# A change to a kernel

A Trainium2 kernel in Tile for eight cores. Each change is traced through the code before it is run; then its result is given, and at the end why.

## The inputs

From the reference program:

~~~python
D_MODEL = 1024
BATCH = 1
SEQ = 256
DEPTH = 1
HEAD_DIM = 64
N_HEADS_SWA = 8
N_KV_SWA = 2
GROUP_SWA = N_HEADS_SWA // N_KV_SWA
WINDOW = 128
N_HEADS_MOBA = 8
MOBA_BLOCK = 256
MOBA_TOPK = 3
MOBA_QCHUNK = 16
ROPE_THETA = 10000.0
N_EXPERTS = 32
TOP_K = 4
D_FF = D_MODEL
SWIGLU_LIMIT = 7.0
SWIGLU_ALPHA = 1.702
EXPERT_BLOCK = 256
LN_EPS = 1e-5
DEEPNORM_ALPHA = (2 * DEPTH) ** 0.25
DEEPNORM_BETA = (8 * DEPTH) ** -0.25
W_Q_SWA = N_HEADS_SWA * HEAD_DIM
W_KV_SWA = N_KV_SWA * HEAD_DIM
W_MOBA = N_HEADS_MOBA * HEAD_DIM
MIX_WIDTH = W_Q_SWA + W_MOBA
IN_WIDTH = W_Q_SWA + 2 * W_KV_SWA + 3 * W_MOBA
SPLITS = (W_Q_SWA, W_Q_SWA + W_KV_SWA, W_Q_SWA + 2 * W_KV_SWA,
          W_Q_SWA + 2 * W_KV_SWA + W_MOBA, W_Q_SWA + 2 * W_KV_SWA + 2 * W_MOBA)
kernel_name = 'hymba_style_swa_sink_moba_moe_deepnorm'
_drawn_inputs = setup_float32
def setup_float32(seed: int = 0) -> dict:
    key = jax.random.key(0)
    ks = jax.random.split(key, 16)
    f32 = jnp.float32
    def nrm(k, shape, scale):
        return scale * jax.random.normal(k, shape, f32)
    x = jax.random.normal(ks[0], (BATCH, SEQ, D_MODEL), f32)
    col_scale = jnp.concatenate([
        jnp.ones((W_Q_SWA + W_KV_SWA,), f32), jnp.full((W_KV_SWA,), DEEPNORM_BETA, f32),
        jnp.ones((2 * W_MOBA,), f32), jnp.full((W_MOBA,), DEEPNORM_BETA, f32)])
    w_in = nrm(ks[1], (DEPTH, D_MODEL, IN_WIDTH), D_MODEL ** -0.5) * col_scale
    b_in = nrm(ks[2], (DEPTH, IN_WIDTH), 0.02)
    sinks = nrm(ks[3], (DEPTH, N_HEADS_SWA), 1.0)
    w_out = nrm(ks[4], (DEPTH, MIX_WIDTH, D_MODEL), MIX_WIDTH ** -0.5 * DEEPNORM_BETA)
    b_out = nrm(ks[5], (DEPTH, D_MODEL), 0.02)
    ln1_g = 1.0 + nrm(ks[6], (DEPTH, D_MODEL), 0.02)
    ln1_b = nrm(ks[7], (DEPTH, D_MODEL), 0.02)
    w_router = nrm(ks[8], (DEPTH, D_MODEL, N_EXPERTS), D_MODEL ** -0.5)
    b_router = nrm(ks[9], (DEPTH, N_EXPERTS), 0.01)
    w1 = nrm(ks[10], (DEPTH, N_EXPERTS, D_MODEL, 2 * D_FF), D_MODEL ** -0.5 * DEEPNORM_BETA)
    b1 = nrm(ks[11], (DEPTH, N_EXPERTS, 2 * D_FF), 0.02)
    w2 = nrm(ks[12], (DEPTH, N_EXPERTS, D_FF, D_MODEL), D_FF ** -0.5 * DEEPNORM_BETA)
    b2 = nrm(ks[13], (DEPTH, N_EXPERTS, D_MODEL), 0.02)
    ln2_g = 1.0 + nrm(ks[14], (DEPTH, D_MODEL), 0.02)
    ln2_b = nrm(ks[15], (DEPTH, D_MODEL), 0.02)
    return {'x': x, 'w_in': w_in, 'b_in': b_in, 'sinks': sinks, 'w_out': w_out, 'b_out': b_out,
            'ln1_g': ln1_g, 'ln1_b': ln1_b, 'w_router': w_router, 'b_router': b_router,
            'w1': w1, 'b1': b1, 'w2': w2, 'b2': b2, 'ln2_g': ln2_g, 'ln2_b': ln2_b}
def setup_float32(seed=0):
    import zlib
    import numpy as np
    out = dict(_drawn_inputs(seed))
    spreads = {}
    factors = {'b_in': 4.051,
     'sinks': 8.0,
     'b_out': 2.744,
     'b_router': 6.232,
     'b1': 8.0,
     'b2': 6.227,
     'ln2_g': 2.885,
     'ln2_b': 2.865}
    for name, (base, spread) in spreads.items():
        noise = np.random.default_rng([zlib.crc32(name.encode()), seed]).standard_normal(out[name].shape)
        drawn = base * np.exp(spread * noise) if base else spread * noise
        out[name] = __import__('jax').numpy.asarray(drawn.astype(out[name].dtype))
    for name, factor in factors.items():
        out[name] = (out[name] * factor).astype(out[name].dtype)
    return out
def setup_inputs():
    return {k: jnp.asarray(v).astype(jnp.bfloat16) for k, v in setup_float32(0).items()}
~~~

## The kernel

This version passes the check below.

~~~python
import numpy as np
from concourse import mybir
import concourse.bass as bass
F32 = mybir.dt.float32
BF = mybir.dt.bfloat16
I32 = mybir.dt.int32
AF = mybir.ActivationFunctionType
OP = mybir.AluOpType
AX = mybir.AxisListType
ET = mybir.EngineType
NEG = -1.0e30
ALPHA = 2.0 ** 0.25
EPS = 1e-5
C = 72
CAP = C
FAR = 1000.0
def input_shard_spec():
    ax = ("core_a", "core_b", "hbm")
    return {
        "w1": (None, ax, None, None),
        "w2": (None, ax, None, None),
        "b1": (None, ax, None),
        "b2": (None, ax, None),
    }
def rope_tables():
    inv = 1.0 / (10000.0 ** (np.arange(0, 64, 2, dtype=np.float32) / 64.0))
    ang = np.arange(256, dtype=np.float32)[:, None] * inv[None, :].astype(np.float32)
    tab = np.stack([np.cos(ang), np.sin(ang)], axis=1).astype(np.float32)
    return np.ascontiguousarray(np.concatenate([tab[::16], tab[:16]], axis=1).reshape(16, 128))
def kernel(tc, ins, outs):
    nc = tc.nc
    pe, dve, act, pool, sp = nc.tensor, nc.vector, nc.scalar, nc.gpsimd, nc.sync
    x, w_in, b_in = ins["x"][0], ins["w_in"][0], ins["b_in"]
    w1, w2, b1, b2 = ins["w1"][0], ins["w2"][0], ins["b1"][0], ins["b2"][0]
    w_out = ins["w_out"][0]
    out = outs[0][0]
    SYNC = mybir.DependencyInfo(mybir.DependencyClass.Sync, mybir.DependencyReason.DATA)
    rope_d = nc.inline_tensor(rope_tables(), name="rope_tab")
    with (
        tc.sbuf_pool(name="cst", bufs=1) as cst,
        tc.sbuf_pool(name="wts", bufs=3) as wts,
        tc.psum_pool(name="pbig", bufs=6) as pbig,
        tc.psum_pool(name="psm", bufs=2) as psm,
    ):
        def big(shape, name, dt=F32):
            return pbig.tile(shape, dt, tag="big", name=name)
        def sm(shape, name, dt=F32):
            return psm.tile(shape, dt, tag="sm", name=name)
        recvA = cst.tile([128, 4, 512], BF, name="recvA")
        hall = cst.tile([128, 2, 1024], BF, name="hall")
        gall = cst.tile([128, 2, 32], BF, name="gall")
        fin, recvY = hall, recvA
        rq = hall[:, 0, :].rearrange("p (t s c) -> p t s c", t=2, s=8)
        with tc.collective(
            replica_groups=[list(range(8))],
            shared_outs=[recvA[:], hall[:], gall[:]],
            sems=13,
        ) as cc:
            s_rs1, s_h0, s_h1, s_g = cc.sems[:4]
            s_h, s_y, s_fin, s_q = [s_h0, s_h1], cc.sems[4:7], cc.sems[7:11], cc.sems[11:13]
            att = tc.sbuf_pool(name="att", bufs=1)
            ap = att.__enter__()
            early = tc.manual_schedule(engines={ET.PE, ET.DVE, ET.Activation, ET.Pool})
            early.__enter__()
            x_sb = ap.tile([128, 2, 1024], BF, name="x_sb")
            for t in range(2):
                (sp if t == 0 else act).dma_start(out=x_sb[:, t, :], in_=x[t * 128:(t + 1) * 128, :])
            ropeq = ap.tile([16, 128], F32, name="ropeq")
            act.dma_start(out=ropeq[:], in_=rope_d[:, :])
            wr_b = ap.tile([128, 8, 32], BF, name="wr_b")
            act.dma_start(out=wr_b[:].rearrange("p (c k) e -> p c (k e)", c=4), in_=ins["w_router"][0].rearrange("(c p k) e -> p c (k e)", c=4, k=2))
            sink_r = ap.tile([1, 8], BF, name="sink_r")
            bfull = ap.tile([1, 2304], BF, name="bfull")
            act.dma_start(out=bfull[:], in_=b_in[:, :])
            br_b = ap.tile([1, 32], BF, name="br_b")
            warm = cst.tile([128, 512], BF, name="warm")
            dve.memset(warm[:], 0.0)
            pid, pid_v, pid_g = (e_.partition_id() for e_ in (sp, dve, pool))
            def columns(p):
                return p * 256 + (p + 6) // 8 * 256, 576 + p // 4 * 64 + p // 2 * 160 - p * 64
            w_sb = ap.tile([128, 8, 288], BF, name="w_sb")
            b_sb = ap.tile([1, 288], BF, name="b_sb")
            def w_cols(c0, n, k0, k1):
                return w_in[k0 * 128:k1 * 128, bass.ds(c0, n)].rearrange("(k p) c -> p k c", p=128)
            c0, ckv = columns(pid)
            sp.dma_start(out=w_sb[:, 0:4, 0:256], in_=w_cols(c0, 256, 0, 4))
            sp.dma_start(out=w_sb[:, :, 256:288], in_=w_cols(ckv, 32, 0, 8))
            sp.dma_start(out=w_sb[:, 4:8, 0:256], in_=w_cols(c0, 256, 4, 8))
            cb = cst.tile([128, 2], F32, name="cb")
            dve.memset(cb[:, 0:1], 7.0)
            dve.memset(cb[:, 1:2], 7.0 * 1.702)
            cb2 = cst.tile([128, 1], F32, name="cb2")
            act.activation(cb2[:], cb[:, 0:1], AF.Exp)
            wd = []
            def wdma(out_ap, in_ap):
                d = sp.dma_start(out=out_ap, in_=in_ap)
                back = 4 if len(wd) < 48 else 8
                if len(wd) >= back:
                    tc.add_manual_dep(d.ins, wd[-back].ins.name, SYNC, reason="throttle")
                wd.append(d)
            W1, W2 = [], []
            def w1_parts(e):
                a = wts.tile([128, 8, 2048], BF, tag="w1", name=f"w1_{e}")
                W1.append(a)
                return [(a[:, k, n * 1024:(n + 1) * 1024], w1[e, k * 128:(k + 1) * 128, n * 1024:(n + 1) * 1024]) for k in range(8) for n in range(2)]
            def w2_parts(e, cut, pool_, **kw):
                b = pool_.tile([128, 8, 1024], BF, name=f"w2_{e}", **kw)
                W2.append(b)
                v = w2[e].rearrange("(k p) f -> p k f", p=128)
                if cut == 1:
                    return [(b[:, k, :], v[:, k, :]) for k in range(8)]
                if cut == 2:
                    return [(b[:, k:k + 2, n * 512:(n + 1) * 512], v[:, k:k + 2, n * 512:(n + 1) * 512]) for n in range(2) for k in range(0, 8, 2)]
                parts = [(q, k, k + 4) for q in range(3) for k in (0, 4)] + [(3, 0, 3), (3, 3, 5), (3, 5, 7), (3, 7, 8)]
                return [(b[:, k:k2, q * 256:(q + 1) * 256], v[:, k:k2, q * 256:(q + 1) * 256]) for q, k, k2 in parts]
            def load(parts):
                for o_, i_ in parts:
                    wdma(o_, i_)
            names = ("b_out", "ln1_g", "ln1_b", "ln2_g", "ln2_b")
            wo = ap.tile([128, 1024], BF, name="wo")
            vec4 = ap.tile([4, 5, 256], BF, name="vec4")
            small = [(sink_r[:], ins["sinks"][:, :])]
            small += [(wo[64 * h:64 * h + 64, :], w_out[bass.ds(pid * 64 + 512 * h, 64), :]) for h in range(2)]
            small += [(br_b[:], ins["b_router"][:, :])]
            small += [(vec4[:, n_, :], ins[nm_].rearrange("o (c j) -> (o c) j", c=4)) for n_, nm_ in enumerate(names)]
            b1_32 = ap.tile([32, 256], BF, name="b1_32")
            small += [(b1_32[:], b1.rearrange("e (f m) -> (e f) m", f=8))]
            first = w1_parts(0)
            load(first[0:2])
            for n_, (o_, i_) in enumerate(small):
                sp.dma_start(out=o_, in_=i_)
                load(first[n_ + 2:n_ + 3])
            load(first[len(small) + 2:])
            load(w2_parts(0, 1, wts, tag="w2", bufs=2))
            load(w1_parts(1))
            load(w2_parts(1, 1, wts, tag="w2", bufs=2))
            load(w1_parts(2))
            D = ap.tile([128, 128], F32, name="Dpw")
            pool.iota(D[:], pattern=[[-1, 128]], base=0, channel_multiplier=1, allow_small_or_imprecise_dtypes=True)
            def keep_warm(n, name):
                wp = big([128, 512], name)
                for _ in range(n):
                    pe.matmul(wp[:], lhsT=warm[:, 0:128], rhs=warm[:], start=True, stop=True)
            keep_warm(4, "warm0")
            ident = cst.tile([128, 128], BF, name="ident")
            dve.tensor_scalar(out=ident[:], in0=D[:], scalar1=0.0, scalar2=None, op0=OP.is_equal)
            ones = cst.tile([128, 128], BF, name="ones")
            dve.memset(ones[:], 1.0)
            identf = cst.tile([128, 128], F32, name="identf")
            U = cst.tile([128, 128], BF, name="U")
            dve.tensor_scalar(out=identf[:], in0=D[:], scalar1=0.0, scalar2=None, op0=OP.is_equal)
            dve.tensor_scalar(out=U[:], in0=D[:], scalar1=0.0, scalar2=None, op0=OP.is_lt)
            onesf = cst.tile([1, 128], F32, name="onesf")
            dve.memset(onesf[:], 1.0)
            Dm = ap.tile([128, 16], I32, name="Dm")
            pool.iota(Dm[:], pattern=[[-1, 16]], base=16, channel_multiplier=1)
            D8 = ap.tile([128, 8], I32, name="D8")
            pool.iota(D8[:], pattern=[[-16, 8]], base=0, channel_multiplier=1)
            Dq = ap.tile([4, 2, 4, 16], F32, name="Dq")
            pool.iota(Dq[:], pattern=[[0, 2], [1, 4], [0, 16]], base=0, channel_multiplier=-1, allow_small_or_imprecise_dtypes=True)
            Dg = ap.tile([32, 2, 4, 16], F32, name="Dg")
            pool.iota(Dg[:], pattern=[[-16, 2], [0, 4], [-1, 16]], base=0, channel_multiplier=1, allow_small_or_imprecise_dtypes=True)
            tie = ap.tile([1, 32], F32, name="tie")
            pool.iota(tie[:], pattern=[[1, 32]], base=0, channel_multiplier=0, allow_small_or_imprecise_dtypes=True)
            iotaF = cst.tile([128, C], F32, name="iotaF")
            pool.iota(iotaF[:], pattern=[[1, C]], base=-int(FAR), channel_multiplier=0, allow_small_or_imprecise_dtypes=True)
            Dr = ap.tile([16, 3, 8, 16], F32, name="Dr")
            pool.iota(Dr[:, 0:2], pattern=[[-8, 2], [-1, 8], [0, 16]], base=0, channel_multiplier=1, allow_small_or_imprecise_dtypes=True)
            pool.iota(Dr[:, 2], pattern=[[0, 8], [-1, 16]], base=0, channel_multiplier=1, allow_small_or_imprecise_dtypes=True)
            c0g, ckvg = columns(pid_g)
            pool.tensor_copy(b_sb[:, 0:256], bfull[:, bass.ds(c0g, 256)])
            pool.tensor_copy(b_sb[:, 256:288], bfull[:, bass.ds(ckvg, 32)])
            mask = ap.tile([128, 2, 384], BF, name="mask")
            pool.memset(mask[:], 0.0)
            pool.affine_select(out=mask[:, :, 0:128], in_=mask[:, :, 0:128], pattern=[[0, 2], [-1, 128]], compare_op=OP.is_ge, fill=NEG, base=0, channel_multiplier=1)
            pool.affine_select(out=mask[:, :, 128:384], in_=mask[:, :, 128:384], pattern=[[0, 2], [-1, 256]], compare_op=OP.is_ge, fill=NEG, base=128, channel_multiplier=1)
            pool.affine_select(out=mask[:, 0, 128:384], in_=mask[:, 0, 128:384], pattern=[[1, 256]], compare_op=OP.is_gt, fill=NEG, base=0, channel_multiplier=-1)
            sinkx = ap.tile([1, 1], BF, name="sinkx")
            pool.tensor_copy(sinkx[:], sink_r[:, bass.ds(pid_g, 1)])
            xT = ap.tile([128, 8, 256], BF, name="xT")
            for t in range(2):
                for n in range(2):
                    pt = big([128, 4, 128], f"xTp{t}{n}", BF)
                    for k in range(4):
                        pe.transpose(pt[:, k, :], x_sb[:, t, (4 * n + k) * 128:(4 * n + k + 1) * 128], ident[:])
                    (dve.tensor_copy if n == 0 else act.copy)(xT[:, 4 * n:4 * n + 4, t * 128:(t + 1) * 128], pt[:])
            snd = [ap.tile([128, 8, 64], BF, name=f"snd{t}") for t in range(2)]
            for t in range(2):
                dve.memset(snd[t][:], 0.0)
            keep_warm(1, "warm1")
            selb = cst.tile([128, 240], BF, name="selb")
            dve.memset(selb[:], 0.0)
            dve.tensor_scalar(out=Dm[:], in0=Dm[:], scalar1=15, scalar2=None, op0=OP.bitwise_and)
            dve.tensor_scalar(out=selb[:, 112:128], in0=Dm[:], scalar1=0.0, scalar2=None, op0=OP.is_equal)
            def sel(t, c, m=None):
                o = 112 - 64 * t - 16 * c
                return (selb if m is None else m)[:, o:o + 128]
            dve.tensor_scalar(out=D8[:], in0=D8[:], scalar1=-16, scalar2=None, op0=OP.bitwise_and)
            B8 = ap.tile([128, 8], F32, name="B8")
            dve.tensor_scalar(out=B8[:], in0=D8[:], scalar1=0.0, scalar2=None, op0=OP.is_equal)
            mine = ap.tile([128, 1], F32, name="mine")
            dve.tensor_copy(mine[:], B8[:, bass.ds(pid_v, 1)])
            selx = ap.tile([128, 240], BF, name="selx")
            dve.tensor_scalar(out=selx[:], in0=selb[:], scalar1=mine[:], scalar2=None, op0=OP.mult)
            Q4 = ap.tile([4, 128], BF, name="Q4")
            dve.tensor_scalar(out=Q4[:], in0=Dq[:].rearrange("k t c i -> k (t c i)"), scalar1=0.0, scalar2=None, op0=OP.is_equal)
            tokp = ap.tile([32, 128], BF, name="tokp")
            dve.tensor_scalar(out=tokp[:], in0=Dg[:].rearrange("k t c i -> k (t c i)"), scalar1=0.0, scalar2=None, op0=OP.is_equal)
            G4 = cst.tile([128, 128], F32, name="G4")
            wr = ap.tile([128, 8, 32], F32, name="wr")
            br = ap.tile([1, 32], F32, name="br")
            if CAP < C:
                pool.memset(iotaF[:, CAP:C], 1.0e6)
            dve.tensor_scalar(out=Dr[:], in0=Dr[:], scalar1=0.0, scalar2=None, op0=OP.is_equal)
            par = pid_v % 2
            for t in range(2):
                pj = big([128, 288], f"proj{t}")
                for k in range(8):
                    pe.matmul(pj[:], lhsT=xT[:, k, t * 128:(t + 1) * 128], rhs=w_sb[:, k, :], start=(k == 0), stop=False)
                pe.matmul(pj[:], lhsT=ones[0:1, 0:128], rhs=b_sb[:], start=False, stop=True)
                dve.tensor_copy(snd[t][:, bass.ds(par * 4, 4), :], pj[:, 0:256].rearrange("p (h c) -> p h c", h=4))
                dve.tensor_copy(snd[t][:, bass.ds(4 - par * 4, 4), 0:32], pj[:, 256:288].unsqueeze(1).broadcast_to([128, 4, 32]))
                inc = cc.remote_dma_broadcast_einops(rq[:, t], snd[t][:], remote_sem=s_q[t], rearrange="R p S f -> S p R f")
                cc.wait_inc(s_q[t], inc, acquire=[hall[:, 0, t * 512:(t + 1) * 512]])
            skp = sm([128, 1], "skp")
            pe.matmul(skp[:], lhsT=ones[0:1, 0:128], rhs=sinkx[:], start=True, stop=True)
            rng = [slice(0, 128), slice(128, 384)]
            sc = {}
            for t in range(2):
                for h in range(2):
                    s_ = sc[h, t] = big([128, 128 * (t + 1)], f"sc{h}{t}")
                    pe.matmul(s_[:], lhsT=ident[:], rhs=mask[:, h, rng[t]], start=True, stop=False)
            sink = ap.tile([128, 1], F32, name="sink")
            nsink = ap.tile([128, 1], F32, name="nsink")
            dve.tensor_copy(sink[:], skp[:])
            dve.tensor_scalar(out=nsink[:], in0=skp[:], scalar1=-1.0, scalar2=None, op0=OP.mult)
            rp = sm([128, 3, 2, 32], "rp")
            for t in range(3):
                pe.matmul(rp[:, t].rearrange("p s c -> p (s c)"), lhsT=Dr[:, t].rearrange("k a b -> k (a b)"), rhs=ropeq[:, 0:64] if t < 2 else ropeq[:, 64:128], start=True, stop=True)
            rs = ap.tile([128, 3, 2, 32], F32, name="rs")
            dve.tensor_copy(rs[:], rp[:])
            rope = ap.tile([128, 2, 64], F32, name="rope")
            rm = ap.tile([128, 2, 2, 32], F32, name="rm")
            ro = rope[:].rearrange("p t (s c) -> p t s c", s=2)
            fine = [rs[:, 2, s_].unsqueeze(1).unsqueeze(1).broadcast_to([128, 2, 2, 32]) for s_ in range(2)]
            dve.tensor_tensor(out=ro, in0=rs[:, 0:2], in1=fine[0], op=OP.mult)
            dve.tensor_tensor(out=rm[:], in0=rs[:, 0:2], in1=fine[1], op=OP.mult)
            dve.tensor_tensor(out=ro[:, :, 0], in0=ro[:, :, 0], in1=rm[:, :, 1], op=OP.subtract)
            dve.tensor_tensor(out=ro[:, :, 1], in0=ro[:, :, 1], in1=rm[:, :, 0], op=OP.add)
            qk = ap.tile([128, 2, 4, 64], BF, name="qk")
            v = ap.tile([128, 2, 128], BF, name="v")
            qkT = ap.tile([128, 2, 2, 128], BF, name="qkT")
            A = ap.tile([128, 2, 3, 2, 32], F32, name="ropeA")
            B = ap.tile([128, 2, 3, 2, 32], F32, name="ropeB")
            Ak = ap.tile([128, 2, 2, 32], F32, name="Ak")
            Bk = ap.tile([128, 2, 2, 32], F32, name="Bk")
            rv = rq.rearrange("p t (s b) (d c) -> p t s b d c", b=2, d=2)
            pid_a = act.partition_id()
            g, ga, gg = pid_v // 4, pid_a // 4, pid_g // 4
            pts = []
            for t in range(2):
                hd = rv[:, t, 0:3, bass.ds(g, 1)].rearrange("p s b d c -> p (s b) d c")
                dve.tensor_tensor(out=A[:, t], in0=hd, in1=rope[:, t, 0:32].unsqueeze(1).unsqueeze(1).broadcast_to([128, 3, 2, 32]), op=OP.mult)
                for d in range(2):
                    dve.scalar_tensor_tensor(
                        out=B[:, t, :, d, :], in0=hd[:, :, 1 - d, :], scalar=(-1.0, 1.0)[d],
                        in1=rope[:, t, 32:64].unsqueeze(1).broadcast_to([128, 3, 32]), op0=OP.mult, op1=OP.mult)
                dve.tensor_tensor(out=qk[:, t, 0:3].rearrange("p s c -> p (s c)"), in0=A[:, t].rearrange("p s d c -> p (s d c)"),
                                  in1=B[:, t].rearrange("p s d c -> p (s d c)"), op=OP.add)
                act.copy(v[:, t, 64:128].unsqueeze(1), rq[:, t].rearrange("p (s b) c -> p s b c", b=2)[:, 3, bass.ds(ga, 1)])
                act.copy(v[:, t, 0:64].rearrange("p (s c) -> p s c", s=2), rv[:, t, 2:4, bass.ds(1 - ga, 1), 0].rearrange("p s b c -> p (s b) c"))
                ka = rv[:, t, 0:2, bass.ds(1 - gg, 1), 0].rearrange("p s b c -> p (s b) c")
                pool.tensor_tensor(out=Ak[:, t], in0=ka, in1=rope[:, t, 0:32].unsqueeze(1).broadcast_to([128, 2, 32]), op=OP.mult)
                pool.tensor_tensor(out=Bk[:, t], in0=ka, in1=rope[:, t, 32:64].unsqueeze(1).broadcast_to([128, 2, 32]), op=OP.mult)
                kt = qk[:, t, 3].rearrange("p (d c) -> p d c", d=2)
                pool.tensor_tensor(out=kt[:, 0], in0=Ak[:, t, 0], in1=Bk[:, t, 1], op=OP.subtract)
                pool.tensor_tensor(out=kt[:, 1], in0=Ak[:, t, 1], in1=Bk[:, t, 0], op=OP.add)
                pt = sm([128, 2, 128], f"qkTp{t}", BF)
                pe.transpose(pt[:, 1, :], qk[:, t, 0:2].rearrange("p h c -> p (h c)"), ident[:])
                act.copy(qkT[:, t, 1], pt[:, 1])
                pts.append(pt)
            for t in range(2):
                pe.transpose(pts[t][64:128, 0, :], qk[:, t, 2], ident[:])
                pe.transpose(pts[t][0:64, 0, :], qk[:, t, 3], ident[:])
                (act.copy if t == 0 else dve.tensor_copy)(qkT[:, t, 0], pts[t][:, 0])
            for t in range(2):
                for h in range(2):
                    hp = slice(64 * h, 64 * h + 64)
                    pe.matmul(sc[h, t][:], lhsT=qkT[hp, t, 1, :], rhs=qkT[hp, 0:t + 1, 0, :], start=False, stop=True)
            G4p = sm([128, 128], "G4p")
            pe.matmul(G4p[:], lhsT=tokp[:], rhs=tokp[:], start=True, stop=True)
            act.mul(G4[:], G4p[:], 0.25)
            pool.tensor_copy(wr[:], wr_b[:])
            dve.scalar_tensor_tensor(out=br[:], in0=tie[:], scalar=-1.0e-7, in1=br_b[:], op0=OP.mult, op1=OP.add)
            p_sb = ap.tile([128, 2, 384], BF, name="p_sb")
            pT = ap.tile([128, 2, 3, 128], BF, name="pT")
            mx = ap.tile([128, 4], F32, name="mx")
            nm = ap.tile([128, 4], F32, name="nm")
            den = ap.tile([128, 4], F32, name="den")
            es = ap.tile([128, 2], F32, name="es")
            rd = ap.tile([128, 4], F32, name="rd")
            oT = ap.tile([128, 256], BF, name="oT")
            mixs = ap.tile([128, 2, 1024], BF, name="mixs")
            def softmax_front(t):
                for h in range(2):
                    u = slice(2 * t + h, 2 * t + h + 1)
                    dve.tensor_reduce(out=mx[:, u], in_=sc[h, t][:], axis=AX.X, op=OP.max)
                    if h == 0:
                        dve.tensor_scalar(out=nm[:, u], in0=mx[:, u], scalar1=-0.125, scalar2=nsink[:], op0=OP.mult, op1=OP.min)
                    else:
                        dve.tensor_scalar(out=nm[:, u], in0=mx[:, u], scalar1=-0.125, scalar2=None, op0=OP.mult)
                    act.activation(p_sb[:, h, rng[t]], sc[h, t][:], AF.Exp, bias=nm[:, u], scale=0.125, accum_out=den[:, u])
                    if h == 0:
                        act.activation(es[:, t:t + 1], nm[:, u], AF.Exp, bias=sink[:])
            def softmax_back(t):
                dve.tensor_tensor(out=den[:, 2 * t:2 * t + 1], in0=den[:, 2 * t:2 * t + 1], in1=es[:, t:t + 1], op=OP.add)
                dve.reciprocal(rd[:, 2 * t:2 * t + 2], den[:, 2 * t:2 * t + 2])
                for h in range(2):
                    dve.tensor_scalar(out=p_sb[:, h, rng[t]], in0=p_sb[:, h, rng[t]], scalar1=rd[:, 2 * t + h:2 * t + h + 1], scalar2=None, op0=OP.mult)
            def attend(t):
                ptp = sm([128, 2, t + 1, 128], f"pTp{t}", BF)
                j0 = t
                for h in range(2):
                    for j in range(t + 1):
                        pe.transpose(ptp[:, h, j, :], p_sb[:, h, (j0 + j) * 128:(j0 + j + 1) * 128], ident[:])
                (dve.tensor_copy if t == 0 else act.copy)(pT[:, :, j0:j0 + t + 1, :], ptp[:])
                oTp = sm([128, 128], f"oTp{t}")
                for h in range(2):
                    op_ = slice(64 * h, 64 * h + 64)
                    for j in range(t + 1):
                        pe.matmul(oTp[op_, :], lhsT=v[:, j, op_], rhs=pT[:, h, j0 + j, :], start=(j == 0), stop=(j == t), skip_group_check=True)
                ts = slice(t * 128, (t + 1) * 128)
                dve.tensor_copy(oT[:, ts], oTp[:])
                mps = [big([128, 512], f"mix{t}{n}") for n in range(2)]
                for n in range(2):
                    pe.matmul(mps[n][:], lhsT=oT[:, ts], rhs=wo[:, n * 512:(n + 1) * 512], start=True, stop=True)
                return mps
            def evac_mix(t, mps):
                dve.tensor_copy(mixs[:, t, 0:512], mps[0][:])
                act.copy(mixs[:, t, 512:1024], mps[1][:])
            softmax_front(0)
            softmax_front(1)
            softmax_back(0)
            mps0 = attend(0)
            softmax_back(1)
            evac_mix(0, mps0)
            mps1 = attend(1)
            evac_mix(1, mps1)
            rA = recvA[:].rearrange("p a b -> p (a b)").rearrange("p (t d) -> p t d", t=2)
            inc = cc.remote_dma_broadcast_einops(rA, mixs[:], remote_sem=s_rs1, rearrange="R (S i) t d -> S (R i) t d", sizes={"S": 8})
            early.__exit__(None, None, None)
            cc.wait_inc(s_rs1, inc, acquire=[recvA[:]])
            xop = sm([128, 256], "xop")
            for t in range(2):
                for c in range(4):
                    pe.matmul(xop[:], lhsT=sel(t, c, selx), rhs=x_sb[:, t, c * 256:(c + 1) * 256], start=(t == 0 and c == 0), stop=(t == 1 and c == 3))
            xr = ap.tile([128, 256], F32, name="xr")
            dve.tensor_scalar(out=xr[:], in0=xop[:], scalar1=ALPHA, scalar2=None, op0=OP.mult)
            b1p = sm([128, 2, 32], "b1p", BF)
            b1T = cst.tile([128, 2, 4, 8], F32, name="b1T")
            for s_ in range(2):
                pe.transpose(b1p[:, s_, :], b1_32[:, s_:256:2], ident[0:32, 0:32])
            dve.tensor_copy(b1T[:, 0].rearrange("p e f -> p (e f)"), b1p[:, 0, :])
            dve.tensor_scalar(out=b1T[:, 1].rearrange("p e f -> p (e f)"), in0=b1p[:, 1, :], scalar1=1.0, scalar2=None, op0=OP.add)
            vecs = {}
            for n_ in range(1, 5):
                vp = sm([128, 256], f"vp{n_}")
                pe.matmul(vp[:], lhsT=Q4[:], rhs=vec4[:, n_, :], start=True, stop=True)
                vt = cst.tile([128, 256], F32, name="v_" + names[n_])
                act.copy(vt[:], vp[:])
                vecs[names[n_]] = vt
            def layer_norm(zp, st, gname, pool_, pfx):
                st6 = pool_.tile([128, 6], F32, name=pfx + "st6")
                dve.bn_stats(out=st6[:], in_=zp)
                mv = pool_.tile([128, 2], F32, name=pfx + "mv")
                dve.bn_aggr(out=mv[:], in_=st6[:])
                dve.scalar_tensor_tensor(out=mv[:, 1:2], in0=mv[:, 0:1], scalar=mv[:, 0:1], in1=mv[:, 1:2], op0=OP.mult, op1=OP.add)
                pe.matmul(st, lhsT=G4[:], rhs=mv[:], start=True, stop=True)
                es = pool_.tile([128, 1], F32, name=pfx + "es")
                dve.tensor_scalar(out=es[:], in0=st[:, 1:2], scalar1=EPS, scalar2=None, op0=OP.add)
                m2 = pool_.tile([128, 1], F32, name=pfx + "m2")
                dve.tensor_scalar(out=m2[:], in0=st[:, 0:1], scalar1=st[:, 0:1], scalar2=st[:, 1:2], op0=OP.mult, op1=OP.min)
                sd = pool_.tile([128, 1], F32, name=pfx + "sd")
                act.activation(sd[:], m2[:], AF.Sqrt, scale=-1.0, bias=es[:])
                tt = pool_.tile([128, 256], F32, name=pfx + "tt")
                dve.scalar_tensor_tensor(out=tt[:], in0=zp, scalar=st[:, 0:1], in1=vecs[gname][:], op0=OP.subtract, op1=OP.mult)
                rstd = pool_.tile([128, 1], F32, name=pfx + "rstd")
                dve.reciprocal(rstd[:], sd[:])
                return tt, rstd
            st1 = sm([128, 2], "l1sp")
            zp = big([128, 256], "z1p")
            pe.matmul(zp[:], lhsT=Q4[:], rhs=vec4[:, 0, :], start=True, stop=False)
            pe.matmul(zp[:], lhsT=identf[:], rhs=xr[:], start=False, stop=False)
            for t in range(2):
                for c in range(4):
                    pe.matmul(zp[:], lhsT=sel(t, c), rhs=rA[:, t, c * 256:(c + 1) * 256], start=False, stop=(t == 1 and c == 3))
            tt, rstd = layer_norm(zp[:], st1[:], "ln1_g", ap, "l1")
            hb = cst.tile([128, 256], BF, name="hb")
            dve.scalar_tensor_tensor(out=hb[:], in0=tt[:], scalar=rstd[:], in1=vecs["ln1_b"][:], op0=OP.mult, op1=OP.add)
            for a in range(2):
                inc = sum(
                    cc.remote_dma_broadcast_einops(hall[:, a, t * 512:(t + 1) * 512], hb[64 * t + 32 * a:64 * t + 32 * a + 32], remote_sem=s_h[a], repeat="R (q i) j -> S (R i) (q j)", sizes={"q": 2})
                    for t in range(2)
                )
                cc.wait_inc(s_h[a], inc, acquire=[hall[:, a, :]])
            h32 = cst.tile([128, 256], F32, name="h32")
            dve.scalar_tensor_tensor(out=h32[:], in0=tt[:], scalar=rstd[:], in1=vecs["ln1_b"][:], op0=OP.mult, op1=OP.add)
            lg = sm([32, 32], "lg")
            pe.matmul(lg[:], lhsT=onesf[:, 0:32], rhs=br[:], start=True, stop=False)
            keep_warm(3, "warm2")
            hT = ap.tile([128, 2, 4, 32], F32, name="hT")
            hTp = [big([128, 128], f"hTp{k}") for k in range(2)]
            for k in range(2):
                pe.transpose(hTp[k][:], h32[:, k::2], identf[:])
                (dve.tensor_copy if k == 0 else act.copy)(hT[:, k].rearrange("p c (i t) -> p c i t", t=2), hTp[k][:].rearrange("p (t c i) -> p c i t", t=2, c=4))
            for k in range(2):
                for c in range(4):
                    pe.matmul(lg[:], lhsT=hT[:, k, c, :], rhs=wr[:, c * 2 + k, :], start=False, stop=(c == 3 and k == 1))
            keep_warm(16, "warm3")
            l_sb = ap.tile([32, 32], F32, name="l_sb")
            dve.tensor_copy(l_sb[:], lg[:])
            top8 = ap.tile([32, 8], F32, name="top8")
            dve.max(top8[:], l_sb[:])
            nmx = ap.tile([32, 1], F32, name="nmx")
            dve.tensor_scalar(out=nmx[:], in0=top8[:, 0:1], scalar1=-1.0, scalar2=None, op0=OP.mult)
            el = ap.tile([32, 32], F32, name="el")
            act.activation(el[:], l_sb[:], AF.Exp, bias=nmx[:])
            gs = ap.tile([32, 1], F32, name="gs")
            em = ap.tile([32, 32], F32, name="em")
            dve.scalar_tensor_tensor(out=em[:], in0=l_sb[:], scalar=top8[:, 3:4], in1=el[:], op0=OP.is_ge, op1=OP.mult, accum_out=gs[:])
            dve.reciprocal(gs[:], gs[:])
            gb = ap.tile([32, 32], BF, name="gb")
            dve.tensor_scalar(out=gb[:], in0=em[:], scalar1=gs[:], scalar2=None, op0=OP.mult)
            inc = cc.remote_dma_broadcast_einops(gall[:].rearrange("p t e -> p (t e)"), gb[:], remote_sem=s_g, repeat="R (i t) e -> S (R i) (t e)", sizes={"t": 2})
            cc.wait_inc(s_g, inc, acquire=[gall[:]])
            hr = cst.tile([128, 256], F32, name="hr")
            dve.tensor_scalar(out=hr[:], in0=h32[:], scalar1=ALPHA, scalar2=None, op0=OP.mult)
            att.__exit__(None, None, None)
            moe = tc.sbuf_pool(name="moe", bufs=1)
            mp_ = moe.__enter__()
            yxb = mp_.tile([128, 2, 1024], BF, name="yxb")
            pool.memset(yxb[:], 0.0)
            gl = mp_.tile([128, 2, 4], F32, name="gl")
            dve.tensor_copy(gl[:], gall[:, :, bass.ds(pid_v * 4, 4)])
            mk = mp_.tile([128, 2, 4], BF, name="mk")
            dve.tensor_scalar(out=mk[:], in0=gl[:], scalar1=0.0, scalar2=None, op0=OP.is_gt)
            posp = sm([128, 3, 4], "posp")
            pe.matmul(posp[:, 0, :], lhsT=U[:], rhs=mk[:, 0, :], start=True, stop=True)
            pe.matmul(posp[:, 1, :], lhsT=U[:], rhs=mk[:, 1, :], start=True, stop=False)
            pe.matmul(posp[:, 1, :], lhsT=ones[:], rhs=mk[:, 0, :], start=False, stop=True)
            pe.matmul(posp[:, 2, :], lhsT=ones[:], rhs=mk[:, 0, :], start=True, stop=False)
            pe.matmul(posp[:, 2, :], lhsT=ones[:], rhs=mk[:, 1, :], start=False, stop=True)
            pos = mp_.tile([128, 2, 4], F32, name="pos")
            dve.scalar_tensor_tensor(out=pos[:], in0=mk[:], scalar=-FAR, in1=posp[:, 0:2, :], op0=OP.mult, op1=OP.add)
            cnt = mp_.tile([1, 5], I32, name="cnt")
            dve.tensor_copy(cnt[:, 0:4], posp[0:1, 2, :])
            dve.tensor_reduce(out=cnt[:, 4:5], in_=posp[0:1, 2, :], axis=AX.X, op=OP.max)
            P = mp_.tile([128, 2, 4, C], BF, name="P")
            PG = mp_.tile([128, 2, 4, C + 1], BF, name="PG")
            io4 = iotaF[:].unsqueeze(1).broadcast_to([128, 4, C])
            for t in range(2):
                dve.tensor_tensor(out=P[:, t], in0=io4, in1=pos[:, t, :].unsqueeze(2).broadcast_to([128, 4, C]), op=OP.is_equal)
            xg = mp_.tile([128, 8, 4 * C], BF, name="xg")
            Ysb = mp_.tile([128, 4, 1024], BF, name="Ysb")
            PGT = mp_.tile([128, 4, 2, 128], BF, name="PGT")
            def gl_tiles(nm_, c_in_sm=False):
                a = [big([128, 512], f"{nm_}{s}") for s in range(2)]
                c_ = sm([128, 2, C], f"{nm_}c") if c_in_sm else big([128, 2, C], f"{nm_}c")
                return a + [c_]
            def unit(G, f, s):
                return G[s][:, f * C:(f + 1) * C] if f < 7 else G[2][:, s, :]
            def bias1(G):
                for s in range(2):
                    pe.matmul(G[s][:, 0:7 * C], lhsT=b1x[:, 0, s:256:2], rhs=E9[:, 0:7].rearrange("p f c -> p (f c)"), start=True, stop=False, skip_group_check=True)
                for s in range(2):
                    pe.matmul(G[2][:, s, :], lhsT=b1x[:, 0, s:256:2], rhs=E9[:, 7], start=(s == 0), stop=False, skip_group_check=True)
            def swiglu(G, e=None, cuts=(0, 7, 8)):
                r = mp_.tile([128, 8, C], F32, name="r", tag="r")
                l1 = mp_.tile([128, 8, C], F32, name="l1", tag="l1")
                a_ = mp_.tile([128, 8, C], BF, name="actT", tag="actT", bufs=4)
                for lo, hi in zip(cuts, cuts[1:]):
                    sl = slice(lo, hi)
                    if lo < 7:
                        gs_, ls_ = (G[s][:, lo * C:hi * C].rearrange("p (f c) -> p f c", c=C) for s in range(2))
                    else:
                        gs_, ls_ = G[2][:, 0:1, :], G[2][:, 1:2, :]
                    if e is not None:
                        bs = [b1T[:, s, e, sl].unsqueeze(2).broadcast_to([128, hi - lo, C]) for s in range(2)]
                        dve.tensor_tensor(out=r[:, sl], in0=gs_, in1=bs[0], op=OP.add)
                        dve.tensor_tensor(out=l1[:, sl], in0=ls_, in1=bs[1], op=OP.add)
                        gs_, ls_ = r[:, sl], l1[:, sl]
                    act.activation(r[:, sl], gs_, AF.Relu, scale=-1.0, bias=cb[:, 0:1])
                    act.activation(r[:, sl], r[:, sl], AF.Silu, scale=-1.702, bias=cb[:, 1:2])
                    dve.tensor_scalar(out=l1[:, sl], in0=ls_, scalar1=8.0, scalar2=-6.0, op0=OP.min, op1=OP.max)
                    dve.scalar_tensor_tensor(out=a_[:, sl], in0=r[:, sl], scalar=1.0 / 1.702, in1=l1[:, sl], op0=OP.mult, op1=OP.mult)
                return a_
            def stage1(e, G):
                for k in range(8):
                    for f in range(8):
                        for s in range(2):
                            pe.matmul(unit(G, f, s), lhsT=W1[e][:, k, 256 * f + s:256 * (f + 1):2], rhs=xg[:, k, e * C:(e + 1) * C],
                                      start=(k == 0 and (f == 0 or (f == 7 and s == 0))), stop=(k == 7), skip_group_check=True)
                return swiglu(G, e)
            halves = [slice(0, 512), slice(512, 1024)]
            posx = mp_.tile([128, 2, 1], F32, name="posx")
            PGx = mp_.tile([128, 2, C], BF, name="PGx")
            Px = mp_.tile([128, 2, C], BF, name="Px")
            hk = Ysb[:, 3, 0:256].rearrange("p (t m) -> p t m", t=2)
            hallv = hall[:].rearrange("p a (t c) -> p a t c", t=2)
            hallk = xg[:].rearrange("p k s -> p (k s)")[:, 0:2048].rearrange("p (k t m) -> p k t m", k=8, t=2)
            xk = mp_.tile([128, C], BF, name="xk")
            b1x = mp_.tile([9, 1, 256], BF, name="b1x")
            De = mp_.tile([8, 8, C], F32, name="De")
            E9 = mp_.tile([9, 8, C], BF, name="E9")
            glx = mp_.tile([128, 2, 1], F32, name="glx")
            def extra(e):
                dve.tensor_scalar(out=posx[:], in0=posx[:], scalar1=-float(CAP), scalar2=None, op0=OP.add)
                for t in range(2):
                    dve.tensor_scalar(out=Px[:, t, :], in0=iotaF[:], scalar1=posx[:, t, :], scalar2=None, op0=OP.is_equal)
                    dve.tensor_scalar(out=PGx[:, t, :], in0=Px[:, t, :], scalar1=glx[:, t, :], scalar2=None, op0=OP.mult)
                tx = sm([C, 2, 128], "tx", BF)
                for t in range(2):
                    pe.transpose(tx[:, t, :], PGx[:, t, :], ident[:])
                act.copy(PGT[0:C, 0], tx[:])
                G = gl_tiles("GX")
                bias1(G)
                wx = Ysb[:, 0:2, :].rearrange("p a b -> p (a b)")
                dve.tensor_copy(hallk.rearrange("p (a k) t m -> p a k t m", a=2), hallv.rearrange("p a t (k m) -> p a k t m", m=128))
                with tc.For_i(0, 8) as k:
                    pool.dma_start(out=wx, in_=w1[bass.ds(e, 1), bass.ds(k * 128, 128), :].rearrange("o p f -> (o p) f"))
                    dve.tensor_copy(hk, hallk[:, bass.ds(k, 1), :, :].rearrange("p o t m -> p (o t) m"))
                    gx = sm([128, C], "gx")
                    for t in range(2):
                        pe.matmul(gx[:], lhsT=hk[:, t, :], rhs=Px[:, t, :], start=(t == 0), stop=(t == 1))
                    dve.tensor_copy(xk[:], gx[:])
                    for f in range(8):
                        for s in range(2):
                            pe.matmul(unit(G, f, s), lhsT=wx[:, 256 * f + s:256 * (f + 1):2], rhs=xk[:], start=False, stop=True, skip_group_check=True)
                ax = swiglu(G)
                yx = [big([C, 512], f"YX{n}") for n in range(2)]
                for n in range(2):
                    pe.matmul(yx[n][:], lhsT=warm[:, 0:C], rhs=warm[:], start=True, stop=False, skip_group_check=True)
                with tc.For_i(0, 8) as f:
                    pool.dma_start(out=Ysb[:, 2, :], in_=w2[bass.ds(e, 1), bass.ds(f * 128, 128), :].rearrange("o p f -> (o p) f"))
                    dve.tensor_copy(xk[:].unsqueeze(1), ax[:, bass.ds(f, 1), :])
                    for n in range(2):
                        pe.matmul(yx[n][:], lhsT=xk[:], rhs=Ysb[:, 2, halves[n]], start=False, stop=True, skip_group_check=True)
                for n in range(2):
                    dve.tensor_copy(Ysb[0:C, 3, halves[n]], yx[n][:])
                    for t in range(2):
                        yt = sm([128, 512], "yt")
                        pe.matmul(yt[:], lhsT=PGT[0:C, 0, t, :], rhs=Ysb[0:C, 3, halves[n]], start=True, stop=True)
                        dve.tensor_tensor(out=yxb[:, t, halves[n]], in0=yxb[:, t, halves[n]], in1=yt[:], op=OP.add)
            cmax = nc.values_load(cnt[0:1, 4:5], min_val=0, max_val=256)
            with tc.If(cmax > CAP):
                pool.memset(b1x[:, :, 0:256:2], 0.0)
                pool.memset(b1x[:, :, 1:256:2], 1.0)
                pool.iota(De[:], pattern=[[-1, 8], [0, C]], base=0, channel_multiplier=1, allow_small_or_imprecise_dtypes=True)
                pool.memset(E9[:], 1.0)
                pool.tensor_scalar(out=E9[0:8], in0=De[:], scalar1=0.0, scalar2=None, op0=OP.is_equal)
                with tc.For_i(0, 4) as e:
                    ce = nc.values_load(cnt[0:1, bass.ds(e, 1)], min_val=0, max_val=256)
                    dve.tensor_copy(posx[:], pos[:, :, bass.ds(e, 1)])
                    dve.tensor_copy(glx[:], gl[:, :, bass.ds(e, 1)])
                    pool.dma_start(out=b1x[0:8, 0, :], in_=b1[bass.ds(e, 1), :].rearrange("o (f m) -> (o f) m", f=8))
                    with tc.For_i(CAP, ce, CAP):
                        extra(e)
            keep_warm(5, "warm4")
            for k in range(8):
                gp = big([128, 4 * C], f"gp{k}")
                for t in range(2):
                    pe.matmul(gp[:], lhsT=hallv[:, k // 4, t, (k % 4) * 128:(k % 4 + 1) * 128], rhs=P[:, t].rearrange("p e c -> p (e c)"), start=(t == 0), stop=(t == 1))
                (dve.tensor_copy if k % 2 == 0 else act.copy)(xg[:, k, :], gp[:])
            sp.dma_start(out=Ysb[C:C + 1, :, :], in_=b2.rearrange("(o e) f -> o e f", o=1))
            load(w1_parts(3))
            load(w2_parts(2, 2, mp_))
            load(w2_parts(3, 4, wts, tag="w2", bufs=2))
            a0 = stage1(0, gl_tiles("GL0"))
            for t in range(2):
                dve.tensor_copy(PG[:, t, :, C:C + 1], gl[:, t, :].unsqueeze(2))
                dve.tensor_tensor(out=PG[:, t, :, 0:C], in0=P[:, t], in1=gl[:, t, :].unsqueeze(2).broadcast_to([128, 4, C]), op=OP.mult)
            tp = sm([C + 1, 4, 2, 128], "PGTp", BF)
            for e in range(4):
                for t in range(2):
                    pe.transpose(tp[:, e, t, :], PG[:, t, e, :], ident[:])
            act.copy(PGT[0:C + 1], tp[:])
            a1 = stage1(1, gl_tiles("GL1"))
            def stage2(yp, e, a_, cols):
                for f in range(8):
                    pe.matmul(yp[:], lhsT=a_[:, f, :], rhs=W2[e][:, f, cols], start=(f == 0), stop=(f == 7))
            def expert_out(e, a_, ns=(0, 1)):
                for n in ns:
                    yp = sm([C, 512], f"Yp{e}{n}")
                    stage2(yp, e, a_, halves[n])
                    (dve.tensor_copy if n == 0 else act.copy)(Ysb[0:C, e, halves[n]], yp[:])
            expert_out(0, a0)
            a2 = stage1(2, gl_tiles("GL2"))
            expert_out(1, a1)
            yT = [[big([128, 512], f"yT{t}{n}") for n in range(2)] for t in range(2)]
            G3 = gl_tiles("GL3", True)
            def bank(v, n):
                v = v.rearrange("p (q j) -> p q j", q=4)
                return v[:, 0:4:3, :] if n == 0 else v[:, 1:3, :]
            def place(cols):
                q, o = cols.start // 256, cols.start % 256 + (256 if cols.start >= 512 else 0)
                return (0 if q in (0, 3) else 1), slice(o, o + cols.stop - cols.start)
            def scatter(e, cols, stop=False):
                n, o = place(cols)
                for t in range(2):
                    pe.matmul(yT[t][n][:, o], lhsT=PGT[0:C + 1, e, t, :], rhs=Ysb[0:C + 1, e, cols], start=False, stop=stop, skip_group_check=True)
            qs = [slice(q * 256, (q + 1) * 256) for q in range(4)]
            for t in range(2):
                for n in range(2):
                    pe.matmul(yT[t][n][:], lhsT=ident[:], rhs=bank(yxb[:, t, :], n), start=True, stop=False, skip_group_check=True)
            for e in range(2):
                for n in range(2):
                    for t in range(2):
                        pe.matmul(yT[t][n][:], lhsT=PGT[0:C + 1, e, t, :], rhs=bank(Ysb[0:C + 1, e, :], n), start=False, stop=False, skip_group_check=True)
            a3 = stage1(3, G3)
            z2p, st2 = G3[0][:, 0:256], G3[1][:, 0:2]
            expert_out(2, a2, [0])
            pe.matmul(z2p, lhsT=identf[:], rhs=hr[:], start=True, stop=False)
            for q in range(2):
                scatter(2, qs[q])
            expert_out(2, a2, [1])
            tail = tc.manual_schedule(engines={ET.PE, ET.DVE, ET.Activation})
            tail.__enter__()
            ys = mp_.tile([128, 4, 2, 256], BF, name="ys")
            yps = [None] * 4
            a7s = mp_.tile([C, 128], BF, name="a7s")
            a7t = mp_.tile([128, 256], BF, name="a7t")
            pe.matmul(G3[1][0:C, 384:512], lhsT=a3[:, 7, :], rhs=ident[:], start=True, stop=True, skip_group_check=True)
            dve.tensor_copy(a7s[:], G3[1][0:C, 384:512])
            def part(q, fs):
                if q == 3:
                    outs_ = [(yps[3][0], slice(768, 896)), (yps[3][1], slice(896, 1024))]
                else:
                    outs_ = [(yps[q], qs[q])]
                for f in fs:
                    for yp, cols in outs_:
                        pe.matmul(yp, lhsT=a3[:, f, :], rhs=W2[3][:, f, cols], start=(f == 0), stop=(f == (6 if q == 3 else 7)), skip_group_check=True)
            def tokens_out(q):
                for t in range(2):
                    n, o = place(qs[q])
                    (act.copy if t == 1 else dve.tensor_copy)(ys[:, q, t, :], yT[t][n][:, o])
            def send(n, q0, q1):
                inc = cc.remote_dma_broadcast_einops(recvY[:, q0:q1, :].rearrange("p q f -> p (q f)"), ys[:, q0:q1].rearrange("p q t j -> p (q t j)"), remote_sem=s_y[n], rearrange="R (S i) f -> S (R i) f", sizes={"S": 8})
                cc.wait_inc(s_y[n], inc, acquire=[recvY[:, q0:q1, :]])
            def receive(q):
                for t in range(2):
                    pe.matmul(z2p, lhsT=sel(t, q), rhs=recvY[:, q, t * 256:(t + 1) * 256], start=False, stop=(q == 3 and t == 1))
            for q in range(3):
                yps[q] = sm([C, 256], f"Yp3_{q}")[:]
                part(q, range(0, 4))
                if q == 0:
                    pe.matmul(G3[1][:, 128:384], lhsT=a7s[:], rhs=PGT[0:C, 3].rearrange("p t m -> p (t m)"), start=True, stop=True, skip_group_check=True)
                    act.copy(a7t[:], G3[1][:, 128:384])
                    scatter(2, qs[2])
                    scatter(2, qs[3])
                else:
                    scatter(3, qs[q - 1])
                    tokens_out(q - 1)
                part(q, range(4, 8))
                dve.tensor_copy(Ysb[0:C, 3, qs[q]], yps[q])
            send(0, 0, 2)
            yps[3] = [sm([C, 128], "Yp3_3")[:], G3[1][0:C, 128:256]]
            part(3, range(0, 7))
            dve.tensor_copy(Ysb[0:C, 3, 768:896], yps[3][0])
            act.copy(Ysb[0:C, 3, 896:1024], yps[3][1])
            scatter(3, qs[2])
            tokens_out(2)
            send(1, 2, 3)
            for t in range(2):
                pe.matmul(yT[t][0][:, place(qs[3])[1]], lhsT=a7t[:, t * 128:(t + 1) * 128], rhs=W2[3][:, 7, qs[3]], start=False, stop=False, skip_group_check=True)
            for t in range(2):
                for n in range(2):
                    cols = slice(768 + 128 * n, 896 + 128 * n)
                    pe.matmul(yT[t][0][:, place(cols)[1]], lhsT=PGT[0:C + 1, 3, t, :], rhs=Ysb[0:C + 1, 3, cols], start=False, stop=(n == 1), skip_group_check=True)
            tokens_out(3)
            send(2, 3, 4)
            receive(0)
            receive(1)
            hot = sm([128, 512], "hot")
            for _ in range(2):
                pe.matmul(hot[:], lhsT=warm[:, 0:128], rhs=warm[:], start=True, stop=True)
            receive(2)
            receive(3)
            tail.__exit__(None, None, None)
            tt, rstd = layer_norm(z2p, st2, "ln2_g", mp_, "l2")
            ob = mp_.tile([128, 256], BF, name="ob")
            dve.scalar_tensor_tensor(out=ob[:], in0=tt[:], scalar=rstd[:], in1=vecs["ln2_b"][:], op0=OP.mult, op1=OP.add)
            for t in range(2):
                for a in range(2):
                    r_ = 64 * t + 32 * a
                    inc = cc.remote_dma_broadcast_einops(fin[:, a, t * 512:(t + 1) * 512], ob[r_:r_ + 32], remote_sem=s_fin[2 * t + a], repeat="R (q i) j -> S (R i) (q j)", sizes={"q": 2})
                    cc.wait_inc(s_fin[2 * t + a], inc, acquire=[fin[:, a, t * 512:(t + 1) * 512]])
        for t in range(2):
            for a in range(2):
                (sp if a == 0 else act).dma_start(out=out[t * 128:(t + 1) * 128, a * 512:(a + 1) * 512], in_=fin[:, a, t * 512:(t + 1) * 512])
        moe.__exit__(None, None, None)
~~~

## The check

Each version is built for the chip and then run in the instruction-level simulator with its race detector on. The run must end, and the outputs must be finite and agree with the reference within bounds. A version can fail by a data race, a semaphore race, a deadlock, NaN or inf, wrong values, a read of memory that it has not written, or a refusal by the build. The simulator fills memory that was never written with NaN and refuses most reads of bytes that still belong to an earlier tile. Tile gives a tile its slot at its first write; tiles of one tag take their slots in the order in which the code first writes them, while other ready work may be reordered; a deadlock over slots is found when the kernel is built.

## Change 1, to the kernel above

~~~diff
--- before.py
+++ after.py
@@ -68,7 +68,7 @@
             ropeq = ap.tile([16, 128], F32, name="ropeq")
             act.dma_start(out=ropeq[:], in_=rope_d[:, :])
             wr_b = ap.tile([128, 8, 32], BF, name="wr_b")
-            act.dma_start(out=wr_b[:].rearrange("p (c k) e -> p c (k e)", c=4), in_=ins["w_router"][0].rearrange("(c p k) e -> p c (k e)", c=4, k=2))
+            act.dma_start(out=wr_b[:], in_=ins["w_router"][0].rearrange("(p m) e -> p m e", m=8))
             sink_r = ap.tile([1, 8], BF, name="sink_r")
             bfull = ap.tile([1, 2304], BF, name="bfull")
             act.dma_start(out=bfull[:], in_=b_in[:, :])
@@ -290,7 +290,6 @@
             G4p = sm([128, 128], "G4p")
             pe.matmul(G4p[:], lhsT=tokp[:], rhs=tokp[:], start=True, stop=True)
             act.mul(G4[:], G4p[:], 0.25)
-            pool.tensor_copy(wr[:], wr_b[:])
             dve.scalar_tensor_tensor(out=br[:], in0=tie[:], scalar=-1.0e-7, in1=br_b[:], op0=OP.mult, op1=OP.add)
             p_sb = ap.tile([128, 2, 384], BF, name="p_sb")
             pT = ap.tile([128, 2, 3, 128], BF, name="pT")
@@ -356,6 +355,18 @@
                     pe.matmul(xop[:], lhsT=sel(t, c, selx), rhs=x_sb[:, t, c * 256:(c + 1) * 256], start=(t == 0 and c == 0), stop=(t == 1 and c == 3))
             xr = ap.tile([128, 256], F32, name="xr")
             dve.tensor_scalar(out=xr[:], in0=xop[:], scalar1=ALPHA, scalar2=None, op0=OP.mult)
+            Dw = ap.tile([128, 128], I32, name="Dw")
+            pool.iota(Dw[:], pattern=[[1, 128]], base=0, channel_multiplier=-4)
+            dve.tensor_scalar(out=Dw[:], in0=Dw[:], scalar1=127, scalar2=None, op0=OP.bitwise_and)
+            Sw = ap.tile([128, 4, 128], BF, name="Sw")
+            for r_ in range(4):
+                dve.tensor_scalar(out=Sw[:, r_], in0=Dw[:], scalar1=float(r_), scalar2=None, op0=OP.is_equal)
+            wrp = big([128, 4, 64], "wrp")
+            for c in range(4):
+                ps = slice(32 * c, 32 * c + 32)
+                for r_ in range(4):
+                    pe.matmul(wrp[:, c], lhsT=Sw[ps, r_], rhs=wr_b[ps, 2 * r_:2 * r_ + 2].rearrange("p k e -> p (k e)"), start=(r_ == 0), stop=(r_ == 3), skip_group_check=True, tile_position=(32 * c, 0))
+            act.copy(wr[:].rearrange("p (c k) e -> p c (k e)", c=4), wrp[:])
             b1p = sm([128, 2, 32], "b1p", BF)
             b1T = cst.tile([128, 2, 4, 8], F32, name="b1T")
             for s_ in range(2):
~~~

### Trace

1. Hunks in order.
 - Hunk 1: the `wr_b` load becomes `"(p m) e -> p m e"` with m=8. Same tile [128, 8, 32] BF, same ACT queue.
 - Hunk 2: `pool.tensor_copy(wr[:], wr_b[:])` is removed from the manual section.
 - Hunk 3: adds `Dw` [128,128] I32 and `Sw` [128,4,128] BF in pool `att`, plus PSUM tile `wrp` [128,4,64] F32 of tag "big". It also adds an iota, five DVE ops, 16 matmuls with `tile_position=(32 * c, 0)`, and an ACT copy into `wr`.

2. What does `wr` have to hold? The logits use `rhs=wr[:, c * 2 + k, :]` against `hT[:, k, c, :]`. The old load put row 256c + 2p + k at `wr_b[p, 2c+k]`. The new load puts row 8p+m at `wr_b[p, m]`; both cover 128*8 = 1024 rows and 512 bytes a partition. For row d = 8p+m: c = p//32, target partition p' = 4(p%32) + m//2, k = m%2. So with m = 2r+k, p' = 4(p%32)+r. A mapping of each 32-partition block onto all 128 target partitions is therefore needed.

3. Does `Sw` give that mapping? The iota writes j - 4p; `bitwise_and` 127 makes it (j-4p) mod 128, also for negatives in two's complement.
 - p=0: `Sw[0, r]` is one at j=r.
 - p=33: -132 mod 128 is -4, so j=4+r, which is 4*(33%32)+r.
 - p=127: 4*127 mod 128 = 124, so j=124+r, up to 127.

 Each p and r gives a single one in j. For c=2, r=3, partitions 64..95 feed `wr_b[ps, 6:8]` to p' = 3, 7, ..., 127. The four r fill all 128 outputs. Values are bf16 times 1.0 plus zeros in fp32, so they are exact, and the final layout matches the old one, which closes the value question.

4. Operand rules. The iota into I32 on GpSimd and the integer AND on DVE have the same forms as `Dm`. `is_equal` compares integers 0..127, exact in fp32. The stationary slice is [32,128] and the moving slice [32,64], both BF and both starting at partition 32c, agreeing with row position 32c. The output starts at partition 0, agreeing with column position 0. ACT reads fp32 PSUM and writes fp32 SBUF. GpSimd touches no PSUM.

5. Are the written bits right in one bank? `wrp` holds 4*64*4 = 1024 bytes, one bank. Each `start` at r=0 clears the bits of that whole bank. In program order the c=0 group ends with r=3 before c=1 starts, so no group is open when the next clears; data of earlier columns remains. Columns are 0..63, 64..127, 128..191 and 192..255, disjoint. Accumulation itself is not broken.

6. Can the 16 matmuls touch one bank at the same moment? c=0 uses K=32 at row tile 0, c=1 row tile 32, c=2 row tile 64, c=3 row tile 96, all with 128 columns, hence one tiling mode with four different row tiles. The boundaries are (c=0,r=3) followed by (c=1,r=0), then (c=1,r=3) by (c=2,r=0), then (c=2,r=3) by (c=3,r=0). The Trainium skill's TensorE page says that matmuls in different row groups run concurrently in the array, with starts about 4 ns apart. Their starts and ends keep program order, but their spans overlap.

7. Does anything separate them? Both sides of each boundary write partitions 0..127 of the same bank. The skill's PSUM page states that different row tiles cannot access one bank at the same time and that software must synchronise them; in one bank and quadrant it raises the collision error, or silently wrong sums for very narrow outputs. Here each matmul writes 64 fp32 columns. The disjoint columns do not help, because the conflict is by bank and quadrant.

8. Does an added wait close it? All sixteen are on the PE queue, and Tile gives two TensorE instructions only queue order, which is not enough across row tiles. No semaphore, other-engine result or full-array matmul stands in the loop between c and c+1: `wrp` is one tile, `Sw` and `wr_b` are ready before, and the only consumer is the `act.copy` after the last. The scheduler may put other ready PE work in between, but no line requires it. The suspicion stands at three boundaries.

9. Do other lines share this pattern? The score matmuls with `hp` use row tiles 0 and 64, but `sc[h, t]` gives each head its own "big" tile, so its own bank. `pts[t][64:128, 0, :]` and `[0:64, 0, :]` are column tiles with K=128. The K=1 and K=4 opening matmuls sit at row 0, followed by K=128 ones, a different tiling mode. None has two row tiles of one mode in one bank.

10. Removed copy: who writes `wr` before its first read? `act.copy(wr[:]..., wrp[:])` covers all 128*8*32 elements; the first reader is the `lg` matmul loop later in the text. The RAW edge orders it. Nothing between reads `wr`. The Pool copy's old wait for the `wr_b` DMA passes to the PE matmuls.

11. PSUM slots: `wrp` comes after the `mix` tiles and before `z1p`, and is released after the ACT copy, which waits for no later "big" tile. No cycle among six slots.

12. SBUF: `Dw` adds 512 bytes and `Sw` 1024. With the att phase, `wts` is 131072, `cst` about 19340 and `att` about 53086+1536 = 54622, in all about 205034 of about 212,800 bytes. It fits with over 7 KiB left.

13. Weighing: layout, arithmetic, slots and space close. The remaining fault is the single bank `wrp` written by four row tiles of one mode with nothing ordering their writes. It is present in the instruction stream on any schedule that keeps the boundaries adjacent, and a race detector that covers PSUM bank conflicts should report it before the logits are used. The forecast is a data race in PSUM.

Verdict before the run: it fails with a data race (chance of passing: 8 in 100).

### Result

The version failed with a data race.

~~~text
concourse.bass_interp.WorkerRaceCondition: Worker process crashed during simulation: 1 (exit code 1), 2 (exit code 1), 3 (exit code 1), 4 (exit code 1), 5 (exit code 1), 6 (exit code 1), 7 (exit code 1), 8 (exit code 1)
Worker 1 raised bass_rust.PsumBankConflict: PSUM bank conflict (core 0): PE WRITE(wrp_513) and the earlier PE WRITE(wrp_513) both use PSUM bank 2, partitions 0-31, and nothing orders them: the earlier instruction is PE instruction #169 and engine PE is only synchronized with PE instructions through #141. PSUM collision: two Tensor Engine matmuls from different row tiles (stationary operands at SBUF partitions 0 and 32, tiling mode 32x128) write the same PSUM bank quadrant (partitions 0-127 and 0-127) without ordering. The PE array runs different row tiles of one tiling mode concurrently; on tr [cut]
Prior Instruction I-517 :  PE Matmult out=[dt.float32@wrp_513_set:[[256, 128], [1, 64]]] in=[dt.bfloat16@wr_b_122_set+192:[[256, 32], [1, 64]], dt.bfloat16@Sw_508_set+384:[[512, 32], [1, 128]]] start_tensor_calc=False stop_tensor_calc=True tile_size=(32, 128) tile_position=(0, 0) ldweights=False  layer=timed_kernel
Current Instruction I-518 :  PE Matmult out=[dt.float32@wrp_513_set+64:[[256, 128], [1, 64]]] in=[dt.bfloat16@wr_b_122_set+8192:[[256, 32], [1, 64]], dt.bfloat16@Sw_508_set+16384:[[512, 32], [1, 128]]] start_tensor_calc=True stop_tensor_calc=False tile_size=(32, 128) tile_position=(32, 0) ldweights=False  layer=timed_kernel
Prior Instruction Traceback:
File "kernel.py", line 368, in kernel
pe.matmul(wrp[:, c], lhsT=Sw[ps, r_], rhs=wr_b[ps, 2 * r_:2 * r_ + 2].rearrange("p k e -> p (k e)"), start=(r_ == 0), stop=(r_ == 3), skip_group_check=True, tile_position=(32 * c, 0))
~~~

## Trying a fix

Steps 6 to 8 found this: I-517 is c=0, r=3 at row 0; I-518 is c=1, r=0 at row 32. Both write bank 2; the prior is PE #169, PE being synchronized only through #141. The message is cut after "on tr". Each row tile needs its own bank.

~~~diff
--- before.py
+++ after.py
@@ -362,10 +362,10 @@
             for r_ in range(4):
                 dve.tensor_scalar(out=Sw[:, r_], in0=Dw[:], scalar1=float(r_), scalar2=None, op0=OP.is_equal)
-            wrp = big([128, 4, 64], "wrp")
             for c in range(4):
+                wrp = big([128, 64], f"wrp{c}")
                 ps = slice(32 * c, 32 * c + 32)
                 for r_ in range(4):
-                    pe.matmul(wrp[:, c], lhsT=Sw[ps, r_], rhs=wr_b[ps, 2 * r_:2 * r_ + 2].rearrange("p k e -> p (k e)"), start=(r_ == 0), stop=(r_ == 3), skip_group_check=True, tile_position=(32 * c, 0))
-            act.copy(wr[:].rearrange("p (c k) e -> p c (k e)", c=4), wrp[:])
+                    pe.matmul(wrp[:], lhsT=Sw[ps, r_], rhs=wr_b[ps, 2 * r_:2 * r_ + 2].rearrange("p k e -> p (k e)"), start=(r_ == 0), stop=(r_ == 3), skip_group_check=True, tile_position=(32 * c, 0))
+                act.copy(wr[:, 2 * c:2 * c + 2].rearrange("p k e -> p (k e)"), wrp[:])
             b1p = sm([128, 2, 32], "b1p", BF)
             b1T = cst.tile([128, 2, 4, 8], F32, name="b1T")
~~~

Each of the four groups fills a tile of its own, so no two row tiles share a live bank; a bank is reused only after its ACT copy has read it, which orders the later PE write. Six "big" slots hold four such tiles without a cycle, and SBUF is unchanged. The copies cover all eight blocks of `wr`. What remains is a fault hidden behind the first one, such as in the iota values or in a neighbouring row tile; both look sound. Chance of passing: 88 in 100.

The patched version passed the check.

The run confirms that one tile per `c` removes the conflict and that the values still agree; it was not run on a chip. The patch cures the fault: each row tile writes a bank of its own. A separate bank is not the only cure, as the try had it: a wait that orders one row tile's writes before the next would also do. All three hunks of the change stay. Given up are the single "big" slot and the single evacuation: four slots and four `act.copy` calls take their place. The later boundaries, c=1 to 2 and c=2 to 3, were not tested alone.

## Why change 1 failed

The deciding rule is that of the Trainium skill's PSUM page: different row tiles of one mode may not write one bank quadrant at the same time, and software must order them; queue order does not. Before the change, `pool.tensor_copy(wr[:], wr_b[:])` filled `wr` without any matmul. The page reports error 1004, measured on trn2, for such writes at 4 or more fp32 columns; here there are 64. A chip would be harmed where they overlap (not run).

The trace in hindsight. Step 6 decided the case by listing the boundary (c=0,r=3) to (c=1,r=0), which is the reported pair; steps 7 and 8 supplied the bank rule and the lack of any wait. The space sum holds: 131072 + 19340 + 54622 = 205034 of about 212,800 bytes, over 7 KiB left.

The result settles, for the schedule that ran, that nothing ordered the pair. It does not settle the boundaries from c=1 to c=2 and from c=2 to c=3, since the run stopped at the first. The layout in steps 2 and 3 gets support from the patched version, which keeps the `wr_b` load, `Sw` and the row-tiled matmuls and passes. No second fault appeared.

To carry over. When matmuls run on different row tiles of one tiling mode, check that no two of them write the same PSUM bank and quadrant unless something beyond queue order, such as a wait, orders them; disjoint columns and PE queue order do not suffice.
